# A change to a kernel

A Trainium2 kernel in Tile. Each change is traced through the code before it is run; then its result is given, and at the end why.

## The inputs

From the reference program:

~~~python
D_MODEL = 2048
BATCH = 1
SEQ = 256
DEPTH = 2
CHUNK = 64
N_A_LAYERS = DEPTH // 2
N_B_LAYERS = DEPTH - N_A_LAYERS
HG_KDIM = 128
HG_HEADS = D_MODEL // HG_KDIM
HG_VDIM = D_MODEL // HG_HEADS
HG_FDIM = HG_HEADS * HG_KDIM
HG_BLOCK = CHUNK // 4
FOX_HDIM = 128
FOX_HEADS = D_MODEL // FOX_HDIM
Q_BLOCK = 128
FORGET_BIAS_INIT = 2.0
EPS = 1e-6
DEPTH_2 = 1
RNN_WIDTH = D_MODEL
RNN_BLOCKS = 16
CONV_WIDTH = 4
RG_C = 8.0
N_HEADS = 16
HEAD_DIM = D_MODEL // N_HEADS
KV_RANK = 512
IDX_HEADS = 16
IDX_DIM = 64
TOPK_MAX = 256
PEER_HEADS = 8
PEER_KEYS = 128
PEER_EXPERTS = PEER_KEYS * PEER_KEYS
PEER_QDIM = 256
PEER_TOPK = 16
PEER_CHUNK = 128
SPLITS = (RNN_WIDTH, N_HEADS * HEAD_DIM, KV_RANK, IDX_HEADS * IDX_DIM, IDX_DIM, IDX_HEADS, D_MODEL, D_MODEL)
IN_WIDTH = sum(SPLITS)
_drawn_inputs = setup_inputs
def setup_inputs(seed=0):
    out = dict(first_inputs(seed))
    for name, value in second_inputs(seed + 1).items():
        if name != "x":
            out[name + "_2"] = value
    return out
def setup_inputs(seed=0):
    import zlib
    import numpy as np
    out = dict(_drawn_inputs(seed))
    spreads = {}
    factors = {'k_norm_w': 3.372,
     'b_q_norm_w': 3.721,
     'b_out_norm_w': 2.962,
     'rg_ba_2': 19.397,
     'rg_bx_2': 11.483,
     'kv_norm_g_2': 4.129,
     'idx_ln_g_2': 3.333,
     'idx_ln_b_2': 5.631,
     'conv_b_2': 3.027,
     'norm_ffn_g_2': 3.403}
    for name, (base, spread) in spreads.items():
        noise = np.random.default_rng([zlib.crc32(name.encode()), seed]).standard_normal(out[name].shape)
        drawn = base * np.exp(spread * noise) if base else spread * noise
        out[name] = __import__('jax').numpy.asarray(drawn.astype(out[name].dtype))
    for name, factor in factors.items():
        out[name] = (out[name] * factor).astype(out[name].dtype)
    return out
~~~

## The kernel

This version passes the check below. Parts that the changes do not touch are left out, as marked.

~~~python
import math
from contextlib import ExitStack
import concourse.bass as bass
import concourse.tile as tile
from concourse import mybir
from concourse.masks import make_identity
from concourse._compat import with_exitstack
F32 = mybir.dt.float32
F32R = mybir.dt.float32r
BF = mybir.dt.bfloat16
U8 = mybir.dt.uint8
U32 = mybir.dt.uint32
AF = mybir.ActivationFunctionType
OP = mybir.AluOpType
AX = mybir.AxisListType
PSUM = bass.MemoryType.PSUM
DRAM = bass.MemoryType.DRAM
P = 128
D = 2048
T = 256
TT = T // P
KT = D // P
H = 16
GH = 4
NG = H // GH
EPS = 1e-6
NEG = -1e30
SCALE = 128 ** -0.5
PCOLS = {}
def _pcols():
    c = 0
    for name, n in (("a_norm_w", 16), ("a_lb_logits", 16), ("a_out_norm_w", 16),
                    ("kv_norm_w", 16), ("b_norm_w", 16), ("b_out_norm_w", 16),
                    ("k_norm_w", 1), ("b_q_norm_w", 1), ("kv_f_bias", 1),
                    ("norm_mix_g_2", 16), ("conv_w_2", 64), ("conv_b_2", 16),
                    ("rg_ba_2", 16), ("rg_bx_2", 16), ("rg_lambda_2", 16),
                    ("kv_norm_g_2", 4), ("idx_ln_g_2", 1), ("idx_ln_b_2", 1),
                    ("norm_ffn_g_2", 16)):
        PCOLS[name] = (c, n)
        c += n
    return c
NPAR = _pcols()
NRAW = 3
LOOK_SPLIT = 3
NW4 = 12
class Step:
    def __init__(self, src, mm, ready=None, post=None, row=None):
        self.src, self.mm, self.ready, self.post, self.row, self.pre = src, mm, ready, post, row, None
@with_exitstack
def tile_model(ctx: ExitStack, tc: tile.TileContext, x, xT, par, a_in, a_out, kv_in, kv_f, b_in, b_out,
               d_in, d_kw, d_uk, d_uv, d_rg, d_out, e_q, e_keys, e_u, e_v, f_g, out):
    nc = tc.nc
    V, S, G, PE = nc.vector, nc.scalar, nc.gpsimd, nc.tensor
    const = ctx.enter_context(tc.tile_pool(name="const", bufs=1))
    wpool = ctx.enter_context(tc.tile_pool(name="wpool", bufs=1))
    acts = ctx.enter_context(tc.tile_pool(name="acts", bufs=1))
    work = ctx.enter_context(tc.tile_pool(name="work", bufs=1))
    small = ctx.enter_context(tc.tile_pool(name="small", bufs=3))
    psum = ctx.enter_context(tc.tile_pool(name="psum", bufs=1, space=PSUM))
    ctx.enter_context(tc.manual_schedule())
    def acc_tile(name):
        return psum.tile([P, 2, 512], F32, tag="acc", bufs=2, name=name)
    def side_tile(name):
        return psum.tile([P, 2, 512], F32, tag="side", bufs=2, name=name)
    def w4(name, shape=(P, 1024), dt=F32):
        return work.tile(list(shape), dt, tag="w4", bufs=NW4, name=name)
    def tt_(o, a, b, op):
        V.tensor_tensor(o, a, b, op=op)
    def mul(o, a, b):
        V.tensor_tensor(o, a, b, op=OP.mult)
    def ts(o, a, s1, op0, s2=None, op1=None):
        if s2 is None:
            V.tensor_scalar(o, a, s1, None, op0=op0)
        else:
            V.tensor_scalar(o, a, s1, s2, op0=op0, op1=op1)
    def stt(o, a, s, b, op0, op1):
        V.scalar_tensor_tensor(o, a, s, b, op0=op0, op1=op1)
    def act(o, i, f, bias=0.0, scale=1.0, accum=None):
        if accum is None:
            S.activation(o, i, f, bias=bias, scale=scale)
        else:
            S.activation(o, i, f, bias=bias, scale=scale, accum_out=accum)
    tasks = []
    def spawn(gen):
        tasks.append(gen)
    def pump():
        for g in list(tasks):
            try:
                next(g)
            except StopIteration:
                tasks.remove(g)
    def drain():
        while tasks:
            pump()
    raw, his, los = {}, {}, {}
    def load(j, steps):
        t = wpool.tile([P, 2, 1024], F32, tag="raw", bufs=NRAW, name=f"raw{j}")
        src = steps[2 * j].src.rearrange("p (a n) -> p a n", a=2)
        if j == 0:
            for a in range(2):
                nc.sync.dma_start(t[:, a, :], src[:, a, :])
        else:
            nc.sync.dma_start(t, src)
        raw[2 * j], raw[2 * j + 1] = t[:, 0, :], t[:, 1, :]
    def split_hi(i, steps):
        h = wpool.tile([P, 2, 512], F32R, tag="hi", bufs=LOOK_SPLIT + 2, name=f"hi{i}")
        hf, r, row = h.rearrange("p a n -> p (a n)"), raw[i], steps[i].row
        if row is None:
            act(hf, r, AF.Copy)
        else:
            for q in range(2):
                c = slice(q * 512, (q + 1) * 512)
                act(hf[:, c], r[:, c], AF.Copy, scale=row[:, q:q + 1])
        his[i] = h
    def split_lo(i, steps):
        l = wpool.tile([P, 2, 512], F32R, tag="lo", bufs=LOOK_SPLIT + 1, name=f"lo{i}")
        hf, lf = his[i].rearrange("p a n -> p (a n)"), l.rearrange("p a n -> p (a n)")
        r, row = raw.pop(i), steps[i].row
        if row is None:
            tt_(lf, r, hf.bitcast(F32), OP.subtract)
        else:
            for q in range(2):
                c = slice(q * 512, (q + 1) * 512)
                stt(lf[:, c], r[:, c], row[:, q:q + 1], hf[:, c].bitcast(F32), OP.mult, OP.subtract)
        los[i] = l
    def run(steps):
        n = len(steps)
        for j in range(NRAW):
            load(j, steps)
            load_xT()
        pump()
        nh = nl = 0
        nd = NRAW
        for i, st in enumerate(steps):
            while nl < min(i + LOOK_SPLIT + 1, 2 * i + 2, n):
                while nh < min(nl + 2, n):
                    split_hi(nh, steps)
                    nh += 1
                split_lo(nl, steps)
                nl += 1
                if nl % 2 == 0 and 2 * nd < n:
                    load(nd, steps)
                    nd += 1
            if st.pre is not None:
                st.pre()
            while st.ready is not None and not st.ready():
                assert tasks
                pump()
            st.mm(his.pop(i), los.pop(i))
            if st.post is not None:
                st.post()
            pump()
        drain()
    prm = const.tile([P, NPAR], F32, name="prm")
    nc.scalar.dma_start(prm, par)
    def pcol(name, i=0, n=1):
        c, _ = PCOLS[name]
        return prm[:, c + i:c + i + n]
    ident = const.tile([P, P], F32, name="ident")
    make_identity(nc, ident)
    ones = const.tile([P, P], F32, name="ones")
    V.memset(ones, 1.0)
    mhalf = const.tile([P, 16], F32, name="mhalf")
    V.memset(mhalf, -0.5)
    xs = [acts.tile([P, D], F32, name=f"xs{t}") for t in range(TT)]
    def load_x(c):
        for t in range(TT):
            nc.sync.dma_start(xs[t][:, c * 512:(c + 1) * 512], x[t * P:(t + 1) * P, c * 512:(c + 1) * 512])
    xT_in = []
    def load_xT():
        t = w4(f"xT{len(xT_in)}", (P, 4, T))
        nc.sync.dma_start(t.rearrange("p q t -> p (q t)"), xT[len(xT_in)])
        xT_in.append(t)
    load_xT()
    mask_t = const.tile([P, 6, P], U8, tag="mask", name="masks")
# ... lines 176 to 192 left out
    def rsq(out, ss, inv_n, w):
        m = small.tile([P, 16], F32, tag="rq_m", bufs=3, name="rq_m")[:, :w]
        y = small.tile([P, 16], F32, tag="rq_y", bufs=3, name="rq_y")[:, :w]
        t = small.tile([P, 16], F32, tag="rq_t", bufs=3, name="rq_t")[:, :w]
        ts(m, ss, inv_n, OP.mult, EPS, OP.add)
        G.tensor_tensor(y, m, mhalf[:, :w], op=OP.pow)
        mul(t, y, y)
        mul(t, t, m)
        ts(t, t, -0.5, OP.mult, 1.5, OP.add)
        mul(out, y, t)
    class XT:
        def __init__(self, name, tag, kt=KT):
            self.hi = acts.tile([P, kt, T], F32R, tag=f"{tag}h", name=f"{name}h")
            self.lo = acts.tile([P, kt, T], F32R, tag=f"{tag}l", name=f"{name}l")
            self.n = 0
        def h(self, kt):
            return self.hi[:, kt, :]
        def l(self, kt):
            return self.lo[:, kt, :]
        def done(self):
            return self.n
    class Late:
        def __init__(self, *a):
            self.a, self.x, self.n = a, None, 0
        def get(self):
            if self.x is None:
                self.x = XT(*self.a)
            return self.x
        hi = property(lambda self: self.get().hi)
        lo = property(lambda self: self.get().lo)
        def h(self, kt):
            return self.get().h(kt)
        def l(self, kt):
            return self.get().l(kt)
        def done(self):
            return self.n
    def split4(xt, k0, ps, wn, wi=0):
        h, l = xt.hi[:, k0:k0 + 4, :], xt.lo[:, k0:k0 + 4, :]
        if wn is None:
            act(h, ps, AF.Copy)
            tt_(l, ps, h.bitcast(F32), OP.subtract)
        else:
            for q in range(4):
                act(h[:, q, :], ps[:, q, :], AF.Copy, scale=pcol(wn, wi + q))
            for q in range(4):
                stt(l[:, q, :], ps[:, q, :], pcol(wn, wi + q), h[:, q, :].bitcast(F32), OP.mult, OP.subtract)
        xt.n += 1
    class Stat:
        def __init__(self, name):
            self.ss = small.tile([P, TT, 4], F32, tag="st_ss", bufs=2, name=f"{name}_ss")
            self.r = const.tile([P, TT], F32, tag="st_r", bufs=2, name=f"{name}_r")
            self.rh = const.tile([P, TT], F32, tag="st_rh", bufs=2, name=f"{name}_rh")
            self.R = const.tile([P, T], F32, tag="st_R", bufs=1, name=f"{name}_R")
    def norm_chunk(st, c):
        for t in range(TT):
            junk = work.tile([P, 512], F32, tag="junk", bufs=2, name="junk")
            act(junk, xs[t][:, c * 512:(c + 1) * 512], AF.Square, accum=st.ss[:, t, c:c + 1])
    def norm_fin(st):
        s = small.tile([P, TT], F32, tag="st_s", name="st_s")
        V.tensor_reduce(s, st.ss, axis=AX.X, op=OP.add)
        rsq(st.r, s, 1.0 / D, TT)
        ts(st.rh, st.r, 0.5, OP.mult)
        dg = work.tile([P, T], F32, tag="junk", bufs=2, name="dg")
        for t in range(TT):
            ts(dg[:, t * P:(t + 1) * P], ident, st.r[:, t:t + 1], OP.mult)
        return dg
    def norm_bc(st, dg):
        ps = side_tile("Rps")
        PE.matmul(ps[:, 0, :T], lhsT=ones, rhs=dg, start=True, stop=True)
        act(st.R, ps[:, 0, :T], AF.Copy)
    def x_to_T(c, xt, wn):
        ps = side_tile("xT_ps").rearrange("p a (b t) -> p (a b) t", t=T)
        for q in range(4):
            for t in range(TT):
                k = c * 4 + q
                PE.transpose(ps[:, q, t * P:(t + 1) * P], xs[t][:, k * P:(k + 1) * P], ident)
        yield
        split4(xt, c * 4, ps, wn, c * 4)
        yield
    def resid_norm(st, chunks_ready, xt, wn):
        for c in range(4):
            while chunks_ready[0] <= c:
                yield
            yield from x_to_T(c, xt, wn)
            norm_chunk(st, c)
        yield
        yield from norm_end(st)
    def norm_end(st):
        dg = norm_fin(st)
        yield
        yield
        yield
        norm_bc(st, dg)
        st.done = True
    def a_start():
# ... lines 288 to 293 left out
        load_x(3)
        for c in range(4):
            yield
            norm_chunk(stA, c)
        yield
        yield from norm_end(stA)
    def unit_B(src, xt, cb, name, nk=KT):
        box = {}
        steps = []
        def mm(kt0):
            def f(wh, wl):
                if kt0 == 0:
                    box["acc"] = acc_tile(name)
                a = box["acc"].rearrange("p a (b t) -> p (a b) t", t=T)
                for j in range(4):
                    for q in range(2):
                        kt = kt0 + q
                        w_h, w_l = wh[:, q, j * P:(j + 1) * P], wl[:, q, j * P:(j + 1) * P]
                        PE.matmul(a[:, j, :], lhsT=w_h, rhs=xt.h(kt), start=(kt == 0 and j % 2 == 0), stop=False)
                        PE.matmul(a[:, j, :], lhsT=w_h, rhs=xt.l(kt), start=False, stop=False)
                        PE.matmul(a[:, j, :], lhsT=w_l, rhs=xt.h(kt), start=False,
                                  stop=(kt == nk - 1 and j % 2 == 1))
            return f
        for kt0 in range(0, nk, 2):
            steps.append(Step(src(kt0 // 4), mm(kt0), ready=lambda k=kt0: xt.done() > k // 4))
        steps[-1].post = lambda: spawn(cb(box["acc"].rearrange("p a (b t) -> p (a b) t", t=T)))
        return steps
    def unit_B2(src, xt, cb, name):
        box = {}
        steps = []
        def mm(kt0):
            def f(wh, wl):
                if kt0 == 0:
                    box["acc"] = acc_tile(name)[:, 0, :].rearrange("p (j t) -> p j t", t=T)
                a = box["acc"]
                h4, l4 = (w_.rearrange("p a (b n) -> p (a b) n", n=T) for w_ in (wh, wl))
                for q in range(4):
                    kt = kt0 + q
                    for j in range(2):
                        w_h, w_l = h4[:, q, j * P:(j + 1) * P], l4[:, q, j * P:(j + 1) * P]
                        PE.matmul(a[:, j, :], lhsT=w_h, rhs=xt.h(kt), start=(kt == 0 and j == 0), stop=False)
                        PE.matmul(a[:, j, :], lhsT=w_h, rhs=xt.l(kt), start=False, stop=False)
                        PE.matmul(a[:, j, :], lhsT=w_l, rhs=xt.h(kt), start=False, stop=(kt == KT - 1 and j == 1))
            return f
        for i in range(4):
            steps.append(Step(src(i // 2), mm(4 * i), ready=lambda k=i: xt.done() > k))
        steps[-1].post = lambda: spawn(cb(box["acc"]))
        return steps
    def unit_A(src, xt, cb, name, nk=KT, ready=None, wn=None):
        box = {}
        steps = []
        def mm(kt0):
            def f(wh, wl):
                if kt0 == 0:
                    box["acc"] = acc_tile(name)
                a = box["acc"]
                for t in range(TT):
                    sl = slice(t * P, (t + 1) * P)
                    for q in range(2):
                        kt = kt0 + q
                        PE.matmul(a[:, t, :], lhsT=xt.h(kt)[:, sl], rhs=wh[:, q, :], start=(kt == 0), stop=False)
                        PE.matmul(a[:, t, :], lhsT=xt.h(kt)[:, sl], rhs=wl[:, q, :], start=False, stop=False)
                        PE.matmul(a[:, t, :], lhsT=xt.l(kt)[:, sl], rhs=wh[:, q, :], start=False, stop=(kt == nk - 1))
            return f
        for kt0 in range(0, nk, 2):
            steps.append(Step(src(kt0 // 4), mm(kt0),
                              ready=ready or (lambda k=kt0: xt.done() > k // 4),
                              row=wn and pcol(wn, kt0, 2)))
        steps[-1].post = lambda: spawn(cb(box["acc"]))
        return steps
    def out_units(w, xt, ready_chunks, name):
        def cb(c):
            def g(acc):
                for t in range(TT):
                    xsl = xs[t][:, c * 512:(c + 1) * 512]
                    tt_(xsl, acc[:, t, :], xsl, OP.add)
                ready_chunks[0] += 1
                yield
            return g
        u = [unit_A(lambda p, c=c: w[c, p], xt, cb(c), f"{name}{c}") for c in range(4)]
        return u[0][:6] + u[1][:6] + u[0][6:] + u[1][6:] + u[2] + u[3]
    stA = Stat("stA")
    xtA = Late("xA", "xt0")
    xtO = Late("oA", "xt1")
    lbt = const.tile([P, 4, H], F32, name="lbt")
    e0, lb, homlb, lnlb = (lbt[:, i, :] for i in range(4))
    nhomlb = const.tile([P, H], F32, name="nhomlb")
# ... lines 381 to 395 left out
    A = [dict() for _ in range(NG)]
    def a_q(g):
        def f(acc):
            while not hasattr(stA, "done"):
                yield
            q = w4(f"q{g}", (P, GH, T))
            tt_(q, acc, stA.R[:, None, :].to_broadcast([P, GH, T]), OP.mult)
            A[g]["q"] = q
            yield
        return f
    def a_z(g):
        def f(acc):
            z = w4(f"z{g}", (P, GH, T))
            tt_(z, acc, stA.R[:, None, :].to_broadcast([P, GH, T]), OP.mult)
            yield
            p = w4(f"p{g}", (P, GH, T))
            k = w4(f"k{g}", (P, GH, T))
            e1 = w4(f"e1{g}", (P, GH, T))
            M = w4(f"M{g}", (P, GH, T))
            act(p, z, AF.Tanh, scale=0.5)
            for h in range(GH):
                ts(M[:, h, :], z[:, h, :], 0.0, OP.min, lnlb[:, g * GH + h:g * GH + h + 1], OP.max)
            yield
            stt(z, z, 0.0, M, OP.min, OP.subtract)
            act(z, z, AF.Exp)
            for h in range(GH):
                hh = slice(g * GH + h, g * GH + h + 1)
                act(e1[:, h, :], M[:, h, :], AF.Exp, bias=lnlb[:, hh], scale=-1.0)
                ts(k[:, h, :], p[:, h, :], nhomlb[:, hh], OP.mult, homlb[:, hh], OP.add)
            yield
            stt(p, p, -1.0, p, OP.mult, OP.max)
            yield
            stt(p, p, 1.0, z, OP.add, OP.mult)
            yield
            for h in range(GH):
                hh = slice(g * GH + h, g * GH + h + 1)
                stt(p[:, h, :], p[:, h, :], homlb[:, hh], e1[:, h, :], OP.mult, OP.add)
            act(z, p, AF.Ln)
            yield
            tt_(z, z, M, OP.add)
            at = w4(f"at{g}", (P, TT, GH, P))
            ac = w4(f"ac{g}", (P, GH, P))
            G.memset(at, 0.0)
            A[g]["at"], A[g]["ac"] = at, ac
            spawn(a_levels(g, A[g]["q"], k, z))
            yield
        return f
    def a_levels(g, q, k, c):
        at, ac = A[g]["at"], A[g]["ac"]
        def consume(lv, lhs, rhs):
            if lv == 0:
                yield
            full = side_tile(f"S{g}_{lv}")
            if lv in (6, 7):
                m = 1 << (lv - 1)
# ... lines 451 to 468 left out
            for h in range(GH):
                if lv < 8:
                    for t in range(TT):
                        sl = slice(t * P, (t + 1) * P)
                        o, r = (ps[:, t, h, :], rhs[:, h, sl]) if lv == 0 else (ps[:, t * GH + h], up(rhs[:, h, sl]))
                        PE.matmul(o, lhsT=lhs[:, h, sl], rhs=r, start=True, stop=True)
                else:
                    PE.matmul(ps[:, 0, h, :], lhsT=lhs[:, h, :P], rhs=rhs[:, h, P:], start=True, stop=True)
            yield
# ... lines 478 to 481 left out
            elif lv < 8:
                mk = up(masks[lv - 1])
                V.copy_predicated(at.rearrange("p a h (b two m) -> p (a h) b two m", two=2, m=m)[:, :, :, 1, :],
                                  mk[:, None].to_broadcast([P, TT * GH, P // (2 * m), m]), ps)
            else:
                act(ac, ps[:, 0], AF.Copy)
                A[g]["score"] = True
            yield
        for lv in range(9):
# ... lines 491 to 494 left out
            X = w4(f"X{g}_{lv}", (P, GH, T))
# ... lines 496 to 505 left out
            if m > 1:
                mul(xv[:, :, 0, :], xv[:, :, 0, :], kv[:, :, 0, :])
            else:
                V.tensor_copy(xv[:, :, 0, :], kv[:, :, 0, :])
            mul(xv[:, :, 1, :], xv[:, :, 1, :], qv[:, :, 1, :])
            yield
            spawn(consume(lv, X, X))
    def gate_cb(box, g, st):
        def f(acc):
            sg = w4(f"sg{g}", (P, TT, 512))
            for t in range(TT):
                act(sg[:, t, :], acc[:, t, :], AF.Tanh, scale=st.rh[:, t:t + 1])
            yield
            for t in range(TT):
                stt(sg[:, t, :], sg[:, t, :], 1.0, acc[:, t, :], OP.add, OP.mult)
            box["sg"] = sg
            yield
        return f
    def v_cb(box, g, st, after):
        def f(acc):
            v = w4(f"v{g}", (P, TT, 512))
            for t in range(TT):
                act(v[:, t, :], acc[:, t, :], AF.Copy, scale=st.r[:, t:t + 1])
            box["v"] = v
            yield
            yield from after(g)
        return f
    def head_out(o, box, g, xt, wn, st, rc=None):
# ... lines 534 to 536 left out
        ss = small.tile([P, 8], F32, tag="ho_ss", name="ho_ss")
        rs = small.tile([P, 8], F32, tag="ho_rs", name="ho_rs")
        V.tensor_reduce(ss, sq, axis=AX.X, op=OP.add)
        if rc is not None:
            mul(ss, ss, rc)
            mul(ss, ss, rc)
        rsq(rs, ss, 1.0 / P, 8)
        if rc is not None:
            mul(rs, rs, rc)
        rs2 = rs.rearrange("p (t h) -> p t h", h=GH)
        mul(rs2, rs2, st.rh[:, :, None].to_broadcast([P, TT, GH]))
        yield
        og = w4(f"og{g}", (P, TT, GH, P))
        sg = box["sg"]
        for t in range(TT):
            for h in range(GH):
# ... lines 553 to 555 left out
        yield
        ps = side_tile("oT").rearrange("p a (b t) -> p (a b) t", t=T)
        for h in range(GH):
            for t in range(TT):
                PE.transpose(ps[:, h, t * P:(t + 1) * P], og[:, t, h, :], ident)
        yield
        split4(xt, g * GH, ps, wn, g * GH)
        yield
    def a_pv(g):
        b = A[g]
        while "score" not in b or "sg" not in b or xtO.done() < g:
            yield
        v, at, ac = b["v"], b["at"], b["ac"]
        ps = side_tile("o").rearrange("p a (h e) -> p (a h) e", e=P)
        for h in range(GH):
            vs = [v[:, t, h * P:(h + 1) * P] for t in range(TT)]
            PE.matmul(ps[:, h, :], lhsT=at[:, 0, h, :], rhs=vs[0], start=True, stop=True)
        for h in range(GH):
            vs = [v[:, t, h * P:(h + 1) * P] for t in range(TT)]
            PE.matmul(ps[:, GH + h, :], lhsT=ac[:, h, :], rhs=vs[0], start=True, stop=False)
            PE.matmul(ps[:, GH + h, :], lhsT=at[:, 1, h, :], rhs=vs[1], start=False, stop=True)
        yield
        yield from head_out(ps, b, g, xtO, "a_out_norm_w", stA)
    spawn(a_start())
    steps = []
    def A_unit(n):
        return lambda p: a_in[n, p]
    def seq_A(order):
        for kind, g in order:
            if kind == "q":
                steps.extend(unit_B(A_unit(g), xtA, a_q(g), f"aq{g}"))
            elif kind == "z":
                steps.extend(unit_B(A_unit(4 + g), xtA, a_z(g), f"az{g}"))
            elif kind == "v":
                steps.extend(unit_A(A_unit(8 + g), xtA, v_cb(A[g], g, stA, a_pv), f"av{g}"))
            else:
                steps.extend(unit_A(A_unit(12 + g), xtA, gate_cb(A[g], g, stA), f"ag{g}"))
    seq_A([("q", 0), ("z", 0), ("q", 1), ("z", 1), ("g", 0), ("v", 0), ("q", 2), ("z", 2),
           ("g", 1), ("v", 1), ("q", 3), ("z", 3), ("g", 2), ("v", 2), ("g", 3), ("v", 3)])
    steps[5].pre = lambda: spawn(a_bounds())
    xA_done = [0]
    steps.extend(out_units(a_out, xtO, xA_done, "ao"))
    stB = Stat("stB")
    xtB = Late("xB", "xt0")
    xtP = Late("oB", "xt1")
    steps[-32].pre = lambda: spawn(resid_norm(stB, xA_done, xtB, None))
    cmask = const.tile([P, P], BF, name="cmask")
    identb = const.tile([P, P], BF, name="identb")
# ... lines 604 to 606 left out
    selF = const.tile([48, H], F32R, name="selF")
    ts(selF, ident[:48, :H], -1.0, OP.mult)
    ts(selF[32:], ident[32:48, 32:48], -1.0, OP.mult)
    qws = const.tile([P, 1], F32, name="qws")
    Fd = {}
    B = [dict() for _ in range(NG)]
    def b_forget():
# ... lines 614 to 622 left out
        tt_(fl, fw3, fh.bitcast(F32), OP.subtract)
        while not hasattr(stB, "done"):
            yield
        ps = side_tile("fz")[:H, 0, :T]
        for kt in range(KT):
            PE.matmul(ps, lhsT=fh[:, kt, :], rhs=xtB.h(kt), start=(kt == 0), stop=False)
            PE.matmul(ps, lhsT=fl[:, kt, :], rhs=xtB.h(kt), start=False, stop=False)
            PE.matmul(ps, lhsT=fh[:, kt, :], rhs=xtB.l(kt), start=False, stop=(kt == KT - 1))
        yield
        z = work.tile([P, 2, T], F32, tag="junk", bufs=2, name="zf")[:H]
# ... lines 633 to 638 left out
        act(z1, z1, AF.Ln)
        stt(z0, z0, 0.0, z1, OP.min, OP.add)
        V.tensor_tensor_scan(z1, ones[:H, 0:1].to_broadcast([H, T]), z0, initial=0.0, op0=OP.mult, op1=OP.add)
        F2 = w4("F2", (48, T), F32R)
# ... lines 643 to 647 left out
    def b_norm_T(key, g, wcol, st):
        def f(acc):
            while not hasattr(st, "done"):
                yield
            sq = w4(f"sq{key}{g}", (P, TT, 512))
            for t in range(TT):
                act(sq[:, t, :], acc[:, t, :], AF.Square, scale=st.r[:, t:t + 1])
            yield
            ss = small.tile([P, 8], F32, tag="bn_ss", name="bn_ss")
            rs = small.tile([P, 8], F32, tag="bn_rs", name="bn_rs")
            V.tensor_reduce(ss, sq.rearrange("p t (h d) -> p (t h) d", d=P), axis=AX.X, op=OP.add)
            rsq(rs, ss, 1.0 / P, 8)
            rs2 = rs.rearrange("p (t h) -> p t h", h=GH)
            mul(rs2, rs2, st.r[:, :, None].to_broadcast([P, TT, GH]))
            yield
            kn = sq.rearrange("p t (h d) -> p (t h) d", d=P)
            tt_(kn, acc.rearrange("p t (h d) -> p (t h) d", d=P), rs[:, :, None].to_broadcast([P, 8, P]), OP.mult)
            yield
            yield
            ps = side_tile(f"T{key}").rearrange("p a (b t) -> p (a b) t", t=T)
            for h in range(GH):
                for t in range(TT):
                    PE.transpose(ps[:, h, t * P:(t + 1) * P], kn[:, t * GH + h, :], ident)
            yield
            kT = w4(f"{key}T{g}", (P, GH, T))
            act(kT, ps, AF.Copy, scale=wcol)
            B[g][key] = kT
            yield
        return f
    def softmax_pair(box, g, pr, kT, qT, extra):
        ps = side_tile(f"lg{g}_{pr}")
# ... lines 679 to 691 left out
        mx = small.tile([P, 4], F32, tag="sm_mx", name="sm_mx")
# ... lines 693 to 702 left out
        if "norm" in box:
            rc = small.tile([P, 4], F32, tag="sm_rc", name="sm_rc")
# ... lines 705 to 717 left out
        PT = w4(f"PT{g}_{pr}", (P, 6, P))
# ... lines 719 to 721 left out
    def fox_extra(h):
        def f(t, o):
            n = (t + 1) * P
            PE.matmul(o, lhsT=selF[:, h:h + 1].to_broadcast([48, P]), rhs=Fd["done"][:, :n], start=False, stop=False)
            PE.matmul(o[:, t * P:n], lhsT=identb, rhs=cmask, start=False, stop=True)
        return f
    def b_score(g):
        b = B[g]
        while "k" not in b or "q" not in b or "done" not in Fd:
            yield
        b["sum"] = small.tile([P, 8], F32, tag="sm_sum", name="sm_sum")
        for pr in range(2):
            yield from softmax_pair(b, g, pr, b["k"], b["q"], fox_extra)
        b["score"] = True
    def b_pv(g):
# ... lines 737 to 740 left out
        ps = side_tile("ob").rearrange("p a (h e) -> p (a h) e", e=P)
# ... lines 742 to 750 left out
        rc = small.tile([P, 8], F32, tag="b_rc", name="b_rc")
# ... lines 752 to 755 left out
    def B_unit(w, n):
        return lambda p: w[n, p]
# ... lines 758 to 774 left out
    steps[n0].pre = lambda: spawn(b_forget())
# ... lines 776 to 782 left out
    NQ, NC, NI, NR, NA = 4, 8, 9, 11, 15
    IH, ID = 16, 64
    KWN = ID + IH
    Dd = {}
    Dg = [dict() for _ in range(NG)]
    wi = const.tile([P, TT, IH], F32, name="wi")
    sp4 = const.tile([P, H], F32, name="sp4")
    hba = const.tile([P, H], F32, name="hba")
    hbx = const.tile([P, H], F32, name="hbx")
    def d_lambda():
        lam = pcol("rg_lambda_2", 0, H)
        t0 = small.tile([P, H], F32, tag="dl0", bufs=1, name="dl0")
        t1 = small.tile([P, H], F32, tag="dl1", bufs=1, name="dl1")
        t2 = small.tile([P, H], F32, tag="dl2", bufs=1, name="dl2")
# ... lines 797 to 815 left out
    def d_ckv(acc):
        while not hasattr(stD, "done"):
            yield
        sq = w4("csq", (P, TT, 512))
        ss = small.tile([P, TT], F32, tag="c_ss", name="c_ss")
        rs = small.tile([P, TT], F32, tag="c_rs", name="c_rs")
# ... lines 822 to 829 left out
        yield
        ps = side_tile("cT").rearrange("p a (b t) -> p (a b) t", t=T)
        for q in range(4):
            for t in range(TT):
# ... lines 834 to 837 left out
    def d_kiwi():
# ... lines 839 to 846 left out
        for fw in fws:
# ... lines 848 to 852 left out
            yield
        while not hasattr(stD, "done"):
            yield
        ps = side_tile("kw")[:KWN, 0, :T]
        for kt in range(KT):
            fh, fl = halves[kt // K2]
            k = kt % K2
            PE.matmul(ps, lhsT=fh[:, k, :], rhs=xtD.h(kt), start=(kt == 0), stop=False)
            PE.matmul(ps, lhsT=fl[:, k, :], rhs=xtD.h(kt), start=False, stop=False)
            PE.matmul(ps, lhsT=fh[:, k, :], rhs=xtD.l(kt), start=False, stop=(kt == KT - 1))
        yield
        z = work.tile([KWN, T], F32, tag="junk", bufs=2, name="kwz")
        tt_(z, ps, stD.R[:KWN], OP.mult)
        yield
        ps2 = side_tile("kwT")[:, 0, :2 * KWN].rearrange("p (t n) -> p t n", n=KWN)
        for t in range(TT):
            PE.transpose(ps2[:, t, :], z[:, t * P:(t + 1) * P], ident[:KWN, :KWN])
        yield
        mu = small.tile([P, TT], F32, tag="c_ss", name="kmu")
        ss = small.tile([P, TT], F32, tag="c_ss", name="kss")
        rs = small.tile([P, TT], F32, tag="c_rs", name="krs")
        kcn = work.tile([P, TT, 3, ID], F32, tag="junk", bufs=2, name="kcn")
# ... lines 875 to 886 left out
        yield
        ps3 = side_tile("kiT")[:, 0, :T]
        for t in range(TT):
            PE.transpose(ps3[:, t * P:(t + 1) * P], kn[:, t].rearrange("p j d -> p (j d)"), ident)
# ... lines 891 to 897 left out
        yield
    def d_mulR(key, box):
        def f(acc):
            while not hasattr(stD, "done"):
                yield
            q = w4(f"{key}", (P, GH, T))
            tt_(q, acc, stD.R[:, None, :].to_broadcast([P, GH, T]), OP.mult)
            box[key] = q
            yield
        return f
    def d_index():
        while "ki" not in Dd or "qi0" not in Dd or "qi1" not in Dd:
            yield
        kiT = Dd["ki"]
        isc = w4("isc", (P, TT, T))
        G.memset(isc[:, 0, P:], NEG)
        for t in range(TT):
            n = (t + 1) * P
            for h0 in range(0, IH, 4):
                ps = side_tile("rel").rearrange("p a b -> p (a b)")[:, :4 * n].rearrange("p (h s) -> p h s", s=n)
                for i in range(4):
                    h = h0 + i
# ... lines 920 to 926 left out
                for i in range(4):
                    w = wi[:, t, h0 + i:h0 + i + 1]
                    if h0 + i == 0:
                        ts(isc[:, t, :n], rel[:, i, :], w, OP.mult)
                    else:
                        stt(isc[:, t, :n], rel[:, i, :], w, isc[:, t, :n], OP.mult, OP.add)
        for t in range(TT):
            G.affine_select(isc[:, t, :], isc[:, t, :], pattern=[[-1, T]], compare_op=OP.is_ge, fill=NEG,
                            base=t * P, channel_multiplier=1)
        m8 = small.tile([P, TT, 8], F32, tag="ix_m", bufs=1, name="ix_m")
# ... lines 937 to 941 left out
        mb = const.tile([P, TT, T], BF, tag="mask", name="mb")
# ... lines 943 to 950 left out
    def d_kk(g):
        def f(acc):
            k = w4(f"kk{g}", (P, GH, T))
            act(k, acc, AF.Copy, scale=SCALE)
            Dg[g]["kk"] = k
            yield
        return f
    def d_vv(g):
        def f(acc):
            v = w4(f"vv{g}", (P, TT, 512))
            act(v, acc, AF.Copy)
            Dg[g]["vv"] = v
            yield
        return f
    def dsa_extra(h):
        def f(t, o):
            n = (t + 1) * P
            PE.matmul(o, lhsT=identb, rhs=Dd["mask"][:, t, :n], start=False, stop=True)
        return f
    def d_attn(g):
        b = Dg[g]
        while "q" not in b or "kk" not in b or "vv" not in b or "mask" not in Dd:
            yield
        b["sum"] = small.tile([P, 8], F32, tag="sm_sum", name="sm_sumd")
# ... lines 975 to 977 left out
        v = b["vv"]
        ps = side_tile("oTd").rearrange("p a (b t) -> p (a b) t", t=T)
        for h in range(GH):
            PT, i = b[f"PT{h // 2}"], h % 2
            hs = slice(h * P, (h + 1) * P)
            PE.matmul(ps[:, h, :], lhsT=v[:, 0, hs], rhs=PT[:, i * 3:i * 3 + 2, :].rearrange("p j t -> p (j t)"),
                      start=True, stop=False)
            PE.matmul(ps[:, h, P:], lhsT=v[:, 1, hs], rhs=PT[:, i * 3 + 2, :], start=False, stop=True)
        yield
        o = w4(f"oD{g}", (P, GH, T))
# ... lines 988 to 990 left out
    def d_rnn(g):
        b = Dg[g]
        def f(acc):
            while not hasattr(stD, "done"):
                yield
            x_ = w4(f"xr{g}", (P, GH, T))
            tt_(x_, acc, stD.R[:, None, :].to_broadcast([P, GH, T]), OP.mult)
            rg = w4(f"rg{g}", (P, 2, GH, P))
            nc.sync.dma_start(rg.rearrange("p a n d -> p (a n d)"), d_rg[g])
            yield
            y = w4(f"xc{g}", (P, GH, T))
            for n in range(GH):
                j = g * GH + n
                cw = lambda i: pcol("conv_w_2", i * H + j)
                ts(y[:, n, :], x_[:, n, :], cw(3), OP.mult, pcol("conv_b_2", j), OP.add)
                for i in (2, 1, 0):
                    d = 3 - i
                    stt(y[:, n, d:], x_[:, n, :T - d], cw(i), y[:, n, d:], OP.mult, OP.add)
                yield
            yield
            gt = []
            for a_, hb in ((0, hba), (1, hbx)):
                ps = side_tile("rgp").rearrange("p a (b t) -> p (a b) t", t=T)
                for n in range(GH):
                    PE.matmul(ps[:, n, :], lhsT=rg[:, a_, n, :], rhs=y[:, n, :], start=True, stop=True)
                yield
                th = w4(f"th{a_}_{g}", (P, GH, T))
                for n in range(GH):
                    j = g * GH + n
                    act(th[:, n, :], ps[:, n, :], AF.Tanh, scale=0.5, bias=hb[:, j:j + 1])
                gt.append(th)
            la, ti = gt
            yield
            for n in range(GH):
                j = g * GH + n
                ts(la[:, n, :], la[:, n, :], 1.0, OP.add, sp4[:, j:j + 1], OP.mult)
            e = w4(f"e{g}", (P, GH, T))
            act(e, la, AF.Tanh, scale=-1.0)
            act(la, la, AF.Exp)
            stt(y, ti, 1.0, y, OP.add, OP.mult)
            yield
            act(ti, la, AF.Square)
            yield
            stt(e, ti, 1.0, e, OP.add, OP.mult)
            ts(e, e, 1e-34, OP.max)
            act(e, e, AF.Sqrt, scale=0.25)
            V.memset(la[:, :, 0:1], 0.0)
            yield
            mul(y, y, e)
            yield
            fl = lambda t_: t_.rearrange("p n t -> p (n t)")
            V.tensor_tensor_scan(fl(e), fl(la), fl(y), initial=0.0, op0=OP.mult, op1=OP.add)
            b["y"] = e
            yield
        return f
    def d_mix(g):
        b = Dg[g]
        while "gr" not in b or "y" not in b:
            yield
        act(b["gr"], b["gr"], AF.Tanh, scale=0.5)
        yield
        stt(b["y"], b["gr"], 1.0, b["y"], OP.add, OP.mult)
        while "ga" not in b:
            yield
        act(b["ga"], b["ga"], AF.Tanh, scale=0.5)
        yield
        while "o" not in b:
            yield
        o = b["o"]
# ... lines 1060 to 1068 left out
        yield
    n0 = len(steps)
    def U(n):
        return lambda p: d_in[n, p]
    steps.extend(unit_A(U(NC), xtD, d_ckv, "ckv"))
    for j in range(2):
        steps.extend(unit_B(U(NI + j), xtD, d_mulR(f"qi{j}", Dd), f"qi{j}"))
    steps[n0 - 40].pre = lambda: spawn(d_lambda())
    steps[n0 - 8].pre = lambda: spawn(d_kiwi())
    steps[n0].pre = lambda: spawn(d_index())
    for g in range(NG):
        b = Dg[g]
        n1 = len(steps)
        steps.extend(unit_B(U(NQ + g), xtD, d_mulR("q", b), f"dq{g}"))
        steps.extend(unit_B(lambda p, g=g: d_uk[g, p], xtC, d_kk(g), f"dk{g}", nk=4))
        steps.extend(unit_A(lambda p, g=g: d_uv[g, p], xtC, d_vv(g), f"dv{g}", nk=4))
        steps.extend(unit_B(U(g), xtD, d_rnn(g), f"dx{g}"))
        steps.extend(unit_B(U(NR + g), xtD, d_mulR("gr", b), f"dr{g}"))
        steps.extend(unit_B(U(NA + g), xtD, d_mulR("ga", b), f"da{g}"))
        steps[n1].pre = lambda g=g: (spawn(d_attn(g)), spawn(d_mix(g)))
    xD_done = [0]
    steps.extend(out_units(d_out, xtM, xD_done, "do"))
    EH, EK, TK = 8, 128, 16
    NG16 = TT * EH
    PAIRS = [(i, TK // (i + 1)) for i in range(8)]
    NCAND = sum(n for _, n in PAIRS) + 8
    stE = Stat("stE")
    xtE = Late("xE", "xt0")
    steps[-32].pre = lambda: spawn(resid_norm(stE, xD_done, xtE, "norm_ffn_g_2"))
    Ee = {"q": 0, "route": 0, "nu": 0, "routed": [False] * NG16}
    rows = []
    def e_setup():
        ki = acts.tile([P, 3, EK], F32, tag="xtch", name="keys_iota")
        Ee["keys"], Ee["iota"] = ki[:, 0:2, :], ki[:, 2, :]
        nc.sync.dma_start(Ee["keys"].rearrange("p a k -> p (a k)"), e_keys)
        G.iota(Ee["iota"], pattern=[[1, EK]], base=0, channel_multiplier=0, allow_small_or_imprecise_dtypes=True)
        slots = acts.tile([P, 4, NG16, TK], F32, tag="xtcl", name="slots")
        Ee["idx"] = slots[:, 0].bitcast(U32)
        Ee["gate"], Ee["z"], Ee["a"] = (slots[:, i] for i in (1, 2, 3))
        Ee["dg"] = w4("dg_ring", (P, 8, P))
        rl = acts.tile([P, 2, D], F32, tag="xt1l", name="rows_l")
        rh = acts.tile([P, 2, D], F32, tag="xt1h", name="rows_h")
        yield
        gain_rows(0, rl[:, 0, :])
        rows.extend([rl[:, 1, :], rh[:, 0, :], rh[:, 1, :]])
        yield
    def gain_rows(t, o):
        nc.scalar.dma_start(o, f_g[1:2, :].to_broadcast([P, D]))
        mul(o, xs[t], o)
        Ee["xw", t] = o
    def e_query(h):
        def f(acc):
            while not hasattr(stE, "done"):
                yield
            q = w4(f"eq{h}", (P, 2, T))
            tt_(q, acc, stE.R[:, None, :].to_broadcast([P, 2, T]), OP.mult)
            yield
            if h:
                yield
            ps = side_tile("esc")[:, 0, :].rearrange("p (t k) -> p t k", k=EK)
            for t in range(TT):
                for a_ in range(2):
                    PE.matmul(ps[:, t * 2 + a_, :], lhsT=q[:, a_, t * P:(t + 1) * P], rhs=Ee["keys"][:, a_, :],
                              start=True, stop=True)
            del q
            if h:
                yield
            if h % 2 == 0:
                Ee["s", h // 2] = w4(f"es{h}", (P, 2, 4, EK))
            s = Ee["s", h // 2][:, h % 2]
            act(s, ps, AF.Copy)
            Ee["q"] += 1
            if Ee["q"] == EH:
                wide_rows()
            for t in range(TT):
                while Ee["route"] < t * EH + h or Ee["nu"] < (t * EH + h - 1) * TK - 4:
                    yield
                yield from e_route(h, t, s[:, 2 * t:2 * t + 2, :])
                Ee["route"] += 1
            if h % 2:
                del Ee["s", h // 2]
        return f
    def wide_rows():
        for i in range(NRAW):
            rows.append(wpool.tile([P, D], F32, tag="raw", bufs=NRAW, name=f"rows_w{i}"))
        h = acts.tile([P, 2, D], F32, tag="xt0h", name="rows_xh")
        l = acts.tile([P, 2, D], F32, tag="xt0l", name="rows_xl")
        gain_rows(1, h[:, 0, :])
        rows.extend([h[:, 1, :], l[:, 0, :], l[:, 1, :]])
    def top16(v, i, s):
        V.max(v[:, :8], s)
        V.max_index(i[:, :8], v[:, :8], s)
        V.match_replace(s, v[:, :8], s, -3e38)
        V.max(v[:, 8:], s)
        V.max_index(i[:, 8:], v[:, 8:], s)
    def e_route(h, tt, s):
        buf = w4(f"route{h}_{tt}")
        at = [0]
        def part(*shape):
            k = math.prod(shape)
            o = buf[:, at[0]:at[0] + k]
            at[0] += k
            return o if len(shape) == 1 else o.rearrange("p (a b) -> p a b", b=shape[1])
        v, xi, ii = part(2, TK), part(2, TK), part(2, TK).bitcast(U32)
        cs, ci = part(NCAND), part(NCAND)
        tv, tp, pf, px = part(TK), part(TK).bitcast(U32), part(TK), part(TK)
        sm = part(1)
        gi = tt * EH + h
        for a_ in range(2):
            top16(v[:, a_, :], ii[:, a_, :], s[:, a_, :])
# ... lines 1179 to 1181 left out
        for i, m in PAIRS + [(None, 8)]:
            if i is None:
                a1, b1 = v[:, 0, 8:], v[:, 1, 0:1].to_broadcast([P, m])
                a2, b2 = xi[:, 0, 8:], xi[:, 1, 0:1].to_broadcast([P, m])
            else:
                a1, b1 = v[:, 0, i:i + 1].to_broadcast([P, m]), v[:, 1, :m]
                a2, b2 = xi[:, 0, i:i + 1].to_broadcast([P, m]), xi[:, 1, :m]
            tt_(cs[:, c0:c0 + m], a1, b1, OP.add)
            stt(ci[:, c0:c0 + m], a2, float(EK), b2, OP.mult, OP.add)
            c0 += m
        top16(tv, tp, cs)
        V.tensor_copy(pf, tp)
        yield
        eq = w4("eq", (P, TK, NCAND))
        tt_(eq, Ee["iota"][:, None, :NCAND].to_broadcast([P, TK, NCAND]),
            pf[:, :, None].to_broadcast([P, TK, NCAND]), OP.is_equal)
        tt_(eq, eq, ci[:, None, :].to_broadcast([P, TK, NCAND]), OP.mult)
        V.tensor_reduce(px, eq, axis=AX.X, op=OP.add)
        del eq
        V.tensor_copy(Ee["idx"][:, gi, :], px)
        Ee["routed"][gi] = True
        yield
        ts(tv, tv, tv[:, 0:1], OP.subtract)
        act(tv, tv, AF.Exp, accum=sm)
        yield
        V.reciprocal(sm, sm)
        ts(Ee["gate"][:, gi, :], tv, sm, OP.mult)
        yield
    def gather(dst, table, gi, k):
        G.indirect_dma_start(out=dst, out_offset=None, in_=table, in_offset=bass.IndirectOffsetOnAxis(
            ap=Ee["idx"][:, gi, k:k + 1], axis=0))
    def e_stream():
        us = [(gi, k) for gi in range(NG16) for k in range(TK)]
        nu = nv = 0
        turn = 0
        pend, accs = [], [None] * TT
        while nv < len(us) or pend:
            while rows:
                v_ok = Ee["q"] == EH and nv < min(nu - nu % TK, len(us)) and \
                    (nv // TK < nu // TK - 1 or nu % TK >= 3 or nu == len(us))
                u_ok = nu < len(us) and Ee["routed"][us[nu][0]] and ("xw", us[nu][0] // EH) in Ee
                if v_ok and (turn % 2 or not u_ok):
                    it, nv = ("V",) + us[nv], nv + 1
                elif u_ok:
                    it, nu = ("U",) + us[nu], nu + 1
                    Ee["nu"] = nu
                else:
                    break
                turn += 1
                r = rows.pop(0)
                gather(r, e_u if it[0] == "U" else e_v, it[1], it[2])
                pend.append((it, r))
            if not pend:
                yield
                continue
            (kind, gi, k), r = pend.pop(0)
            t = gi // EH
            if kind == "U":
                V.scalar_tensor_tensor(r, r, stE.r[:, t:t + 1], Ee["xw", t], op0=OP.mult, op1=OP.mult,
                                       accum_out=Ee["z"][:, gi, k:k + 1])
                if k == TK - 1:
                    a_ = Ee["a"][:, gi, :]
                    act(a_, Ee["z"][:, gi, :], AF.Gelu)
                    mul(a_, a_, Ee["gate"][:, gi, :])
            else:
                j = gi % EH * TK + k
                a_ = Ee["a"][:, gi, k:k + 1]
                if gi >= NG16 - 2 and k % 2:
                    stt(xs[t], r, a_, xs[t], OP.mult, OP.add)
                else:
                    if j == 0:
                        accs[t] = [(side_tile if t else acc_tile)(f"vacc{t}_{i}") for i in range(2)]
                    dg = Ee["dg"][:, j % 8, :]
                    act(dg, ident, AF.Copy, scale=a_)
                    last = j == EH * TK - (2 if t == TT - 1 else 1)
                    for c in range(4):
                        PE.matmul(accs[t][c // 2][:, c % 2, :], lhsT=dg, rhs=r[:, c * 512:(c + 1) * 512],
                                  start=(j == 0), stop=last)
                if j == EH * TK - 1:
                    spawn(final_tile(t, accs[t]))
            rows.append(r)
            yield
    stF = Stat("stF")
    Fe = {}
    def final_tile(t, acc):
        if not Fe:
            gB = [w4(f"gB{i}") for i in range(2)]
            Fe["g"] = [gB[c // 2][:, (c % 2) * 512:(c % 2 + 1) * 512] for c in range(4)]
            for i in range(2):
                nc.scalar.dma_start(gB[i], f_g[0:1, i * 1024:(i + 1) * 1024].to_broadcast([P, 1024]))
        xc = [xs[t][:, c * 512:(c + 1) * 512] for c in range(4)]
        r = stF.r[:, t:t + 1]
        for c in range(4):
            tt_(xc[c], acc[c // 2][:, c % 2, :], xc[c], OP.add)
            junk = work.tile([P, 512], F32, tag="junk", bufs=2, name="junk")
            act(junk, xc[c], AF.Square, accum=stF.ss[:, t, c:c + 1])
            yield
        s = small.tile([P, 1], F32, tag="st_s1", name="st_s1")
        V.tensor_reduce(s, stF.ss[:, t, :], axis=AX.X, op=OP.add)
        rsq(r, s, 1.0 / D, 1)
        for c in range(4):
            stt(xc[c], xc[c], r, Fe["g"][c], OP.mult, OP.mult)
            nc.sync.dma_start(out[t * P:(t + 1) * P, c * 512:(c + 1) * 512], xc[c])
        yield
    n0 = len(steps)
    for h in range(EH):
        steps.extend(unit_B2(lambda p, h=h: e_q[h, p], xtE, e_query(h), f"eq{h}"))
    steps[n0].pre = lambda: (spawn(e_setup()), spawn(e_stream()))
    run(steps)
def pack_w(np, w):
    k, n = w.shape
    return np.ascontiguousarray(
        w.reshape(k // 512, 4, P, n // 512, 512).transpose(3, 0, 2, 1, 4)).reshape(n // 512, k // 512, P, 2048)
def pack_params(np, inp):
    m = np.zeros((P, NPAR), np.float32)
    for name, (c, n) in PCOLS.items():
        a = np.asarray(inp[name]).reshape(-1)
        if a.size == n * P:
            m[:, c:c + n] = a.reshape(n, P).T
        elif a.size == P:
            m[:, c] = a
        elif a.size == 64:
            m[:64, c] = a
            m[64:, c] = a
        else:
            m[:a.size, c] = a
    return m
def pack_all(np, inp):
    g = lambda n: np.asarray(inp[n])
    kv = g("kv_w")
    w2 = g("w_in_2")[0]
    small_k = lambda w: np.ascontiguousarray(w.reshape(KT, P, -1).transpose(1, 0, 2)).reshape(P, -1)
    latent = lambda w: pack_w(np, w.transpose(1, 0, 2).reshape(512, D))
    rg = np.stack([g("rg_wa_2")[0], g("rg_wx_2")[0]]).reshape(2, NG, GH, P, P)
    return {
# ... lines 1317 to 1330 left out
        "d_out": pack_w(np, g("w_o_2")[0]),
        "e_q": np.ascontiguousarray(g("peer_wq_2")[0].reshape(2, 8, P, 8, 256).transpose(3, 0, 2, 1, 4)
                                    ).reshape(8, 2, P, 2048),
        "e_keys": np.ascontiguousarray(np.concatenate([g("peer_keys1_2")[0].T, g("peer_keys2_2")[0].T], axis=1)),
# ... lines 1335 to 1338 left out
_INS = ['x', 'xT', 'par', 'a_in', 'a_out', 'kv_in', 'kv_f', 'b_in', 'b_out', 'd_in', 'd_kw', 'd_uk', 'd_uv', 'd_rg', 'd_out', 'e_q', 'e_keys', 'e_u', 'e_v', 'f_g']
_OUTS = [((T, D), 'float32')]
def kernel(**inputs):
# ... lines 1342 to 1345 left out
    from concourse.bass_utils import run_bass_kernel_spmd as _run
    nc = _bacc.Bacc("TRN2", target_bir_lowering=False, num_devices=1)
    packed = pack_all(_np, inputs)
    arrays, args = {}, []
    for name in _INS:
        a = _np.ascontiguousarray(packed[name])
        arrays[f"in_{name}_dram"] = a
        args.append(nc.dram_tensor(f"in_{name}_dram", a.shape, _mybir.dt.from_np(a.dtype), kind="ExternalInput").ap())
    for i, (shape, dtype) in enumerate(_OUTS):
        dt = _mybir.dt.from_np(_np.dtype(dtype))
        args.append(nc.dram_tensor(f"out_{i}_dram", shape, dt, kind="ExternalOutput").ap())
# ... lines 1357 to 1361 left out
~~~

## The check

Each version is built for the chip and then run in the instruction-level simulator with its race detector on. The run must end, and the outputs must be finite and agree with the reference within bounds. A version can fail by a data race, a semaphore race, a deadlock, NaN or inf, wrong values, a read of memory that it has not written, or a refusal by the build. The simulator fills memory that was never written with NaN and refuses most reads of bytes that still belong to an earlier tile. Tile gives a tile its slot at its first write; tiles of one tag take their slots in the order in which the code first writes them, while other ready work may be reordered; a deadlock over slots is found when the kernel is built. The race detector takes semaphore waits and drains, with what follows from them, as order. Queue order serves between TensorE's matmuls and transposes, except in the row-tile case below; on another engine it does not order a compute instruction's write after an earlier compute instruction's read, whatever the distance. It also counts as data races, when nothing orders them, two engines on one PSUM bank and 32-partition quadrant, reads included; two matmuls from different row tiles of one tiling mode into one bank and quadrant; and two Pool instructions in which different Q7 cores both read or both write the same 16 partitions, the cores being counted from each operand's start partition. A wait on an engine's compute instruction covers its earlier compute instructions. Most reads of SBUF or PSUM bytes last written under another tensor's name are refused, padding included.

## Change 1, to the kernel above

~~~diff
--- before.py
+++ after.py
@@ -318,13 +318,13 @@
             steps.append(Step(src(kt0 // 4), mm(kt0), ready=lambda k=kt0: xt.done() > k // 4))
         steps[-1].post = lambda: spawn(cb(box["acc"].rearrange("p a (b t) -> p (a b) t", t=T)))
         return steps
-    def unit_B2(src, xt, cb, name):
+    def unit_B2(src, xt, cb, name, psum_of):
         box = {}
         steps = []
         def mm(kt0):
             def f(wh, wl):
                 if kt0 == 0:
-                    box["acc"] = acc_tile(name)[:, 0, :].rearrange("p (j t) -> p j t", t=T)
+                    box["acc"] = psum_of(name).rearrange("p (j t) -> p j t", t=T)
                 a = box["acc"]
                 h4, l4 = (w_.rearrange("p a (b n) -> p (a b) n", n=T) for w_ in (wh, wl))
                 for q in range(4):
@@ -1095,7 +1095,7 @@
     stE = Stat("stE")
     xtE = Late("xE", "xt0")
     steps[-32].pre = lambda: spawn(resid_norm(stE, xD_done, xtE, "norm_ffn_g_2"))
-    Ee = {"q": 0, "route": 0, "nu": 0, "routed": [False] * NG16}
+    Ee = {"q": 0, "route": 0, "nu": 0, "beat": 0, "routed": [False] * NG16}
     rows = []
     def e_setup():
         ki = acts.tile([P, 3, EK], F32, tag="xtch", name="keys_iota")
@@ -1116,6 +1116,12 @@
         nc.scalar.dma_start(o, f_g[1:2, :].to_broadcast([P, D]))
         mul(o, xs[t], o)
         Ee["xw", t] = o
+    def eq_psum(h, name):
+        if h < 2:
+            return acc_tile(name)
+        if "eq_acc" not in Ee:
+            Ee["eq_acc"] = side_tile("eq_acc")
+        return Ee["eq_acc"]
     def e_query(h):
         def f(acc):
             while not hasattr(stE, "done"):
@@ -1125,7 +1131,14 @@
             yield
             if h:
                 yield
-            ps = side_tile("esc")[:, 0, :].rearrange("p (t k) -> p t k", k=EK)
+            if h == 0:
+                assert "eq_acc" not in Ee
+                ps = side_tile("esc")
+            else:
+                if "esc" not in Ee:
+                    Ee["esc"] = side_tile("esc_r")
+                ps = Ee["esc"]
+            ps = ps[:, h % 2, :].rearrange("p (t k) -> p t k", k=EK)
             for t in range(TT):
                 for a_ in range(2):
                     PE.matmul(ps[:, t * 2 + a_, :], lhsT=q[:, a_, t * P:(t + 1) * P], rhs=Ee["keys"][:, a_, :],
@@ -1217,7 +1230,7 @@
         pend, accs = [], [None] * TT
         while nv < len(us) or pend:
             while rows:
-                v_ok = Ee["q"] == EH and nv < min(nu - nu % TK, len(us)) and \
+                v_ok = nv < min(nu - nu % TK, len(us)) and \
                     (nv // TK < nu // TK - 1 or nu % TK >= 3 or nu == len(us))
                 u_ok = nu < len(us) and Ee["routed"][us[nu][0]] and ("xw", us[nu][0] // EH) in Ee
                 if v_ok and (turn % 2 or not u_ok):
@@ -1260,7 +1273,9 @@
                 if j == EH * TK - 1:
                     spawn(final_tile(t, accs[t]))
             rows.append(r)
-            yield
+            Ee["beat"] += 1
+            if Ee["q"] == EH or nv == 0 or Ee["beat"] % 2:
+                yield
     stF = Stat("stF")
     Fe = {}
     def final_tile(t, acc):
@@ -1285,7 +1300,7 @@
         yield
     n0 = len(steps)
     for h in range(EH):
-        steps.extend(unit_B2(lambda p, h=h: e_q[h, p], xtE, e_query(h), f"eq{h}"))
+        steps.extend(unit_B2(lambda p, h=h: e_q[h, p], xtE, e_query(h), f"eq{h}", lambda name, h=h: eq_psum(h, name)[:, h % 2, :]))
     steps[n0].pre = lambda: (spawn(e_setup()), spawn(e_stream()))
     run(steps)
 def pack_w(np, w):
~~~

### Trace

1. Hunks in order.
- `unit_B2` takes `psum_of` and views its result as [P, 2, 256].
- `Ee` gains `"beat"`.
- `eq_psum` gives heads 0 and 1 an `acc` tile, and heads 2 to 7 one shared `side` tile, `eq_acc`.
- In `e_query`, head 0 takes a `side` tile `esc`. Heads 1 to 7 share `esc_r`. The bank half is `h % 2`.
- `v_ok` loses `Ee["q"] == EH`.
- The stream's `yield` becomes conditional, so some pumps process two items.
- The call site passes `eq_psum(h, name)[:, h % 2, :]`.

2. Shapes. `acc_tile` and `side_tile` are [P, 2, 512]. `[:, h % 2, :]` is [P, 512], one 2 KiB bank, and `"p (j t) -> p j t"` with t=256 gives j=2. The `esc` view has four blocks of 128, as before. The lambda binds `h=h`, and `psum_of` is called only when `kt0 == 0`. PSUM stays at 2×2 + 2×2 = 8 banks.

3. Does `assert "eq_acc" not in Ee` hold? Pumps are counted from P1, the one after the last `do` step. `resid_norm` stands before the chunk-3 callback in `tasks`, so P1 leaves it waiting while the callback sets `ready_chunks` to 4.
- P2 (head 0, step 0): transposes. P3: `split4`, n=4. Step 3 of head 0 needs `done() > 3`, already true.
- P4: `norm_chunk(3)`. P5: `norm_fin`; `e_query(0)` was just spawned and waits.
- P6 and P7 (head 1): yields. P8: `norm_bc`, `stE.done`. `e_query(0)` is later in the list, so it reads its acc in that pump.
- P9 (after head 1's last step): `e_query(0)` reaches the assert and takes `esc`.
- `eq_acc` is created in head 2's step 0, after P9.

The assert holds with one step to spare. Extra pumps in a `ready` loop would only move the tasks further ahead. The chunks 0 to 2 are consumed within the 16 steps of u2 and u3, at two pumps a chunk.

4. `side` slots. First writes run Rps (P8), esc (P9), eq_acc (head 2), esc_r (P11, since `e_query(1)` has one more `yield`). The act of `norm_bc` ends Rps before eq_acc. `act(s, ps, AF.Copy)` of head 0 is issued in P9 itself, ending esc before esc_r. From here both slots are held. Who else asks for a `side` tile? `resid_norm` has ended. The attention and rnn tasks fed `xtM`, which `d_out` has consumed. The remaining one is `(side_tile if t else acc_tile)` with t=1.

5. Can vacc1 be requested while `eq_acc` or `esc_r` still has accesses to come? A V item with t=1 needs `nv < nu - nu % TK`, so nu above 128. A U item with t=1 needs `("xw", 1) in Ee`, set by `wide_rows()` under `Ee["q"] == EH`. That line follows head 7's last `esc_r` read, and its `eq_acc` read is earlier still. Every accessor therefore precedes vacc1's first write, and the slot wait points backwards. Keeping both objects in `Ee` is no obstacle: releases depend on accessors, and `A[g]` likewise keeps 20 `w4` tiles against 12 slots.

6. `acc` slots. Heads 0 and 1 take the slots of do2 and do3, whose readers ran by P1. vacc0_0 and vacc0_1 are now first written while queries run. The first V item needs nu ≥ 19, and `routed[0]` comes only from `e_route` after P9. Head 0's acc was read in P8 and head 1's in P9, and heads 2 up no longer ask for `acc`. The two vacc0 tiles can stay until `final_tile(0)`. In the old arrangement the early V would have blocked head 2 onwards; the move to `side` removes that.

7. Reuse of a bank inside `eq_acc`. Head 2 fills bank 0 and its callback's `tt_(q, acc, ...)` is issued in the pump after its last step. Head 3 fills bank 1. Head 4's first matmul on bank 0 comes four steps after that read in the code, so Tile's access history makes it wait. Head 3's matmuls against head 2's DVE read are in different banks, no collision. Bits: `start=(kt == 0 and j == 0)` clears the whole bank, so j=1 overwrites at kt=0 and adds from then on. Head 4's start likewise clears head 2's bits, and head 3's bank is untouched.

8. `esc_r`: head 1 writes bank 1 at P11 and ScalarE copies at P12. Head 3 writes bank 1 eight pumps later; head 2 uses bank 0. No read touches an unwritten half: each copy covers exactly its four written blocks. Interleaving with V matmuls is harmless, since each vacc chunk has its own bank and its own `start=(j == 0)`.

9. Does V see a valid `a`? `nv < nu - nu % TK` means U k=15 of that group is already in `pend`, which is FIFO, so the Gelu and the gate multiply are issued first. Does the faster stream reach k=15 before `gate` is written? `routed` is set in pump n and `gate` in n+2. Two items a pump give about four to six items by then, with 16 required. The line `ts(Ee["gate"][:, gi, :], ...)` is therefore earlier in the code.

10. Does the stream stall or spin? `if not pend: yield` is intact. An even beat merely handles another item. With nu=16g and unrouted g, both choices stop, but of the stream `e_route` for g needs only nu ≥ 16(g-1)-4, already met. At g=8 the threshold is 108. The three narrow rows alternate through `turn` and are returned after each item.

11. `w4` slots: `dg_ring` now gets its slot earlier, because its first `act(dg, ...)` comes earlier. Live at the busiest query time: four es, up to two or three q, one route, one eq, one dg, at most 10 of 12. Lines of `e_route` are partly left out; the printed ones allocate only `route` and `eq`. The gB pair comes after the q tiles are gone. Rows: `gain_rows` and `wide_rows` are unchanged, and raw and xt0 tags are still taken only after all eight heads.

12. Early V into `dg[:, j % 8]`: ScalarE rewrites a slice after PE has read it eight items before, within one tile, ordered by Tile. Gathers into r wait for the PE or DVE reader the same way.

13. Weighing: no fault is found. The riskiest new access is the vacc1 write into slots of the long-lived `eq_acc` and `esc_r`, closed by `("xw", us[nu][0] // EH) in Ee` with `if Ee["q"] == EH: wide_rows()`. The next is the assert, which holds by one step. The forecast is that the version passes.

Verdict before the run: it passes the check (chance of passing: 88 in 100).

### Result

The version passed the check. It also gave the right result on a Trainium2 chip.

## Why change 1 passed

A near version deadlocked:

~~~text
DeadlockException: Deadlock detected!
Tile Rps_15256 (needed by I-15257, InstMatmult from kernel.py::261) is waiting for a slot of tag 'side' of pool 'psum' (bufs=2); all of that tag's slots are held by eq0_15011, eq1_15173.
Tile raw268_15313 (needed by I-15314, InstDMACopy from kernel.py::103) is waiting for a slot of tag 'raw' of pool 'wpool' (bufs=3); all of that tag's slots are held by raw265_15094, raw266_15171, raw267_15230.
If the tiles on a line above must be live at the same time, raise bufs= for their tag or give some of them another tag.
  line 1359, in kernel: with _tile.TileContext(nc) as tc:
~~~

From that version to this one:

~~~diff
--- before.py
+++ after.py
@@ -319,5 +319,5 @@
         steps[-1].post = lambda: spawn(cb(box["acc"].rearrange("p a (b t) -> p (a b) t", t=T)))
         return steps
-    def unit_B2(src, xt, cb, name):
+    def unit_B2(src, xt, cb, name, psum_of):
         box = {}
         steps = []
@@ -325,5 +325,5 @@
             def f(wh, wl):
                 if kt0 == 0:
-                    box["acc"] = side_tile(name)[:, 0, :].rearrange("p (j t) -> p j t", t=T)
+                    box["acc"] = psum_of(name).rearrange("p (j t) -> p j t", t=T)
                 a = box["acc"]
                 h4, l4 = (w_.rearrange("p a (b n) -> p (a b) n", n=T) for w_ in (wh, wl))
@@ -1117,4 +1117,10 @@
         mul(o, xs[t], o)
         Ee["xw", t] = o
+    def eq_psum(h, name):
+        if h < 2:
+            return acc_tile(name)
+        if "eq_acc" not in Ee:
+            Ee["eq_acc"] = side_tile("eq_acc")
+        return Ee["eq_acc"]
     def e_query(h):
         def f(acc):
@@ -1126,5 +1132,12 @@
             if h:
                 yield
-            ps = side_tile("esc")[:, 0, :].rearrange("p (t k) -> p t k", k=EK)
+            if h == 0:
+                assert "eq_acc" not in Ee
+                ps = side_tile("esc")
+            else:
+                if "esc" not in Ee:
+                    Ee["esc"] = side_tile("esc_r")
+                ps = Ee["esc"]
+            ps = ps[:, h % 2, :].rearrange("p (t k) -> p t k", k=EK)
             for t in range(TT):
                 for a_ in range(2):
@@ -1288,5 +1301,5 @@
     n0 = len(steps)
     for h in range(EH):
-        steps.extend(unit_B2(lambda p, h=h: e_q[h, p], xtE, e_query(h), f"eq{h}"))
+        steps.extend(unit_B2(lambda p, h=h: e_q[h, p], xtE, e_query(h), f"eq{h}", lambda name, h=h: eq_psum(h, name)[:, h % 2, :]))
     steps[n0].pre = lambda: (spawn(e_setup()), spawn(e_stream()))
     run(steps)
~~~

The tightest place is the `side` tag (bufs=2) around `norm_bc`. `e_query` may read a head's accumulator only once `stE.done` is set, and it multiplies by `stE.R`, which `norm_bc` writes from `Rps`, a `side` tile. With P1 the pump after the last `do` step, head 0 starts before P2, head 1 before P6, and `norm_bc` runs in P8.

In the near version `unit_B2` used `side_tile(name)`. `eq0` and `eq1` held both slots, their readers waited for `stE.R`, and `Rps` waited for their slots. The message names exactly this: `Rps_15256` waits, `side` held by `eq0_15011, eq1_15173`. The `raw268` line is likely the backlog behind the stalled matmuls.

Here `if h < 2: return acc_tile(name)` keeps heads 0 and 1 out of `side`. `eq_acc` is first written by head 2's step 0, after P9, when `Rps` has been read by its `act`. `esc` is copied in P9 itself, so `esc_r` finds a slot in P11. Both shared tiles have their last reads before `wide_rows()`, hence before any t=1 U item and vacc1. The rule, that the slots of a tag must not all be held by tiles whose readers need the waiting tile, comes from the message and the code.

The trace in hindsight. The forecast was right. Step 4 decided it, with step 3's pump count: `Rps` in P8 precedes `eq_acc`. The trace never states what would happen with heads 0 and 1 in `side`, but its order closes that risk.
Step 3 is false in "with one step to spare", and step 13 repeats it: the assert runs in P9, and head 2's step 0, which creates `eq_acc`, comes straight after. No pump is spare; one pump later it would trip.
Step 6 is false in "would have blocked head 2 onwards". While `nv == 0` the stream handles one item a pump over three rows, starting at P11 at the earliest, so nu reaches 19 no sooner than P27. Head 6's step 0 comes before P26, so only head 7 could have been blocked.
Step 3 also misplaces chunk 0: it is ready after the last step of u0, and its two pumps fall in the last two steps of u1, before u2 begins. The conclusion stands.
The other counts recount correctly: nu ≥ 19 for the first V, threshold 108, 20 tiles in `A`, 10 of 12 `w4` slots.
Step 11 rests partly on left-out lines of `e_route`, and step 4's ended tasks on partly left-out bodies. The pass settles the slot doubts.

To carry over. When accumulators move to another PSUM tag, list the tiles of that tag which their readers depend on, such as the norm's broadcast tile, and check by pump count that these get their slots before the accumulators hold them all.
